# A change to a kernel

A Trainium2 kernel in raw Bass. Each change is traced through the code before it is run; then its result is given, and at the end why.

## The inputs

From the reference program:

~~~python
D_MODEL = 2048
BATCH = 1
SEQ = 256
DEPTH = 1
BLOCK = 128
N_BRANCH = 4
BRANCH_W = D_MODEL // 4
A_HEADS = 4
A_HD = BRANCH_W // (2 * A_HEADS)
B_WIDTH = BRANCH_W
B_BLOCKS = 8
B_CONV = 4
B_C = 8.0
C_HEADS = 4
C_HD = BRANCH_W // C_HEADS
D_HEADS = 8
D_KV = 2
D_GROUP = D_HEADS // D_KV
D_HD = BRANCH_W // D_HEADS
WINDOW = 128
D_FF = -(-8 * D_MODEL // (3 * 256)) * 256
IN_SIZES = (
    2 * A_HEADS * A_HD, 2 * A_HEADS * A_HD, 2 * A_HEADS * A_HD,
    B_WIDTH, B_WIDTH,
    C_HEADS * C_HD, C_HEADS * C_HD, C_HEADS * C_HD, C_HEADS,
    D_HEADS * D_HD, D_KV * D_HD, D_KV * D_HD,
    N_BRANCH * D_MODEL,
)
IN_COLS = sum(IN_SIZES)
RMS_EPS = 1e-6
NEG_INF = -1e30
BLK = 128
EPS = 1e-6
NEG = -1e30
TINY = 1e-30
FORCE = 1e4
A_DILATIONS = (1, 4, 16)
A_WINDOWS = (128, 512, 2048)
A_GROUPS = 3
A_HD_2 = 128
B_HEADS = 16
B_KV = 2
B_REP = B_HEADS // B_KV
B_HD = 64
CMP_LEN = 32
CMP_STRIDE = 16
CMP_HIDDEN = 128
SLC_LEN = 64
N_SEL = 16
WIN = 512
N_BRANCH_2 = 2
def setup_inputs(seed=0):
    out = dict(first_inputs(seed))
    for name, value in second_inputs(seed + 1).items():
        if name != "x":
            out[name + "_2"] = value
    return out
def setup_inputs(seed=0):
    import zlib
    import numpy as np
    out = dict(_drawn_inputs(seed))
    spreads = {}
    factors = {'b_gate': 5.916,
     'diff_lk1': 2.735,
     'diff_lq2': 2.823,
     'diff_subln': 3.683,
     'lru_ba': 8.0,
     'lru_bx': 8.0,
     'swa_sinks': 8.0,
     'norm_ffn': 2.813,
     'norm_mix_2': 6.435,
     'pe_cmp_k_2': 8.0,
     'norm_x_2': 8.0,
     'norm_mem_2': 8.0,
     'norm_ffn_2': 34.68,
     'norm_final_2': 32.313}
    for name, (base, spread) in spreads.items():
        noise = np.random.default_rng([zlib.crc32(name.encode()), seed]).standard_normal(out[name].shape)
        drawn = base * np.exp(spread * noise) if base else spread * noise
        out[name] = jnp.asarray(drawn.astype(out[name].dtype))
    for name, factor in factors.items():
        out[name] = (out[name] * factor).astype(out[name].dtype)
    return out
~~~

## The kernel

This version passes the check below. Parts that the changes do not touch are left out, as marked.

~~~python
from contextlib import ExitStack, contextmanager
from collections import defaultdict
import math
import numpy as np
import concourse.bass as bass
from concourse import mybir
F32 = mybir.dt.float32
BF16 = mybir.dt.bfloat16
F32R = mybir.dt.float32r
I32 = mybir.dt.int32
U32 = mybir.dt.uint32
ALU = mybir.AluOpType
ACT = mybir.ActivationFunctionType
AX = mybir.AxisListType
P = 128
D = 2048
T = 256
KC = D // P
# ... lines 19 to 26 left out
N_KEYS = 128
TOPK = 16
HALF = N_KEYS // 2
# ... lines 30 to 32 left out
for _name, _w in (
    ("norm_mix", KC), ("norm_ffn", KC), ("norm_final", KC), ("norm_mix_2", KC), ("norm_x_2", KC),
    ("norm_mem_2", KC), ("norm_ffn_2", KC), ("norm_final_2", KC), ("b_gate", 64), ("conv_w", 16),
# ... lines 36 to 45 left out
def weight_stream():
# ... lines 47 to 81 left out
    for half in range(2):
        e = half * HALF
        s.append((f"u{half}", HALF // 8, [("expert_u_2", e + k, 8, full) for k in range(8)]))
        rows(f"v{half}", "expert_v_2", e, HALF)
# ... lines 86 to 131 left out
LOOP_COUNTS = {
# ... lines 133 to 137 left out
    "PE v0": {"begun": 8, "got xkl_ready": 4},
# ... lines 139 to 141 left out
    "ACT ffn": {"hi": 8, "got land0": 1, "got land1": 1, "got land2": 1, "got land3": 1, "gate_ready": 2, "got scaled": 2},
# ... lines 143 to 145 left out
    "ACT v0": {"hi": 8, "got land0": 1, "got land1": 1, "got land2": 1, "got land3": 1, "xkh_ready": 4},
# ... lines 147 to 149 left out
    "DVE ffn": {"lo": 8, "got land0": 1, "got land1": 1, "got land2": 1, "got land3": 1, "got gate_ready": 2, "free_v0": 1, "free_v1": 1, "scaled": 2, "dve": 2, "free_v4": 1, "free_v5": 1},
# ... lines 151 to 153 left out
    "DVE v0": {"lo": 8, "got land0": 1, "got land1": 1, "got land2": 1, "got land3": 1, "xkl_ready": 4, "got xkh_ready": 4},
# ... lines 155 to 157 left out
def build(nc, dram, out):
# ... lines 159 to 162 left out
    with ctx:
        S = {}
# ... lines 165 to 177 left out
        sem("top_m", "top_e", "idx_ready", "lr_ready", "er_ready", "oh_ready", "g1_staged", "g1_out0", "g1_out1", "g1_in0", "g1_in1", "gbuf_free", "w1_free", "lam_a", "lam_b", "early_ready", "masks_free", "out_ready", "y_ready", "xkh_ready", "xkl_ready", "kv2_ready")
        sem("raw_hi", "raw_lo", "scaled", "sq_sum", "sq_added", "gains_ready", "spread", "a_ready", "gg_in", "rs_done", "nq_ready")
        def sb(name, shape, dt=F32):
            return ctx.enter_context(nc.sbuf_tensor(name, shape, dt))
        def place(name, rest, period):
            skip = (rest - nc.sbuf_base) % period
# ... lines 184 to 189 left out
        place("raw", 0, 128)
        xh, xl = x2[:, :, 0, :], x2[:, :, 1, :]
        raw = sb("raw", [P, RING, D])
        wh = sb("wh", [P, 4, HW], F32R)
        wl = sb("wl", [P, 4, HW], F32R)
        par = sb("par", [P, N_PARAMS])
        ident = sb("ident", [P, P])
        ones = sb("ones", [P, P])
        nd_causal = sb("nd_causal", [P, 2, T])
        nd_cmp = sb("nd_cmp", [P, 2, C_CMP])
# ... lines 200 to 206 stand in the diff
        small = sb("small", [P, 64])
        nmax = sb("nmax", [P, 8])
        ssum = sb("ssum", [P, 8])
        rinv = sb("rinv", [P, 8])
        arena0 = nc.sbuf_base + (192 - nc.sbuf_base) % 256
        arena_bytes = (nc.sbuf_usable_end - arena0) // 64 * 64 - 64
        def at(name, kb, shape, dt=F32):
            size = int(np.prod(shape[1:])) * (2 if dt == BF16 else 4)
            assert kb * 1024 + size <= arena_bytes, (name, kb, size, arena_bytes)
            return nc.alloc_sbuf_tensor_at(name, shape, dt, offset=arena0 + int(kb * 1024))
# ... lines 217 to 224 left out
        aa = at("aa", 16, [P, 4, T])
# ... lines 226 to 231 left out
        qs = at("qs", 48, [P, 3, T])
# ... lines 233 to 242 left out
        vt = at("vt", 80, [P, T])
# ... lines 244 to 275 left out
        memT = at("memT", 32, [P, KC, T])
        sq_m = [at("sq_m0", 0, [P, 8, T]), at("sq_m1", 58, [P, 8, T])]
        qx = at("qx", 48, [P, 4, T])
        vt2 = at("vt2", 81, [P, T])
        kx = at("kx", 56, [P, 4, T])
        vx = at("vx", 60, [P, 4, 2, P])
        yx = at("yx", 64, [P, 4, T])
        ag = at("ag", 0, [P, HALF, T])
        e1t = rstd
        e2t = at("e2t", 64, [P, T])
        g_t = at("g_t", 65, [P, T])
# ... lines 287 to 293 stand in the diff
        keysT = at("keysT", 82, [P, 2, P])
        qt = at("qt", 40, [P, 2, 2, T])
        svs = at("svs", 48, [P, 8, 4 * P])
        sv2 = at("sv2", 64, [P, 4, P])
        vtop = at("vtop", 66, [P, 4, TOPK])
        itop = at("itop", 66.25, [P, 4, TOPK], U32)
        itf = at("itf", 66.5, [P, 4, TOPK])
        ctop = at("ctop", 66.75, [P, 2, TOPK])
        cidx = at("cidx", 67, [P, 2, TOPK], U32)
        cij = at("cij", 67.25, [P, 2, 2, TOPK], U32)
# ... lines 304 to 328 left out
        ROUTE_ROW = 32
# ... lines 330 to 373 left out
        def _(pe):
# ... lines 375 to 402 left out
            def awake(n, b, row=xh[:, 15, :]):
                reserve(b)
                for _ in range(n):
                    mm(reg(b), row[:, 0:P], row, start=True, stop=True)
            def awake_till_std(count, row, b=7):
                awake(8, b, row)
                pe.wait_ge(S["rs_std"], count)
                awake(38, b, row)
            def tile_T(b, reader="a", x_h=xh, x_l=xl, spare=None, spare_at=1, between=None):
                reserve(b)
                o = reg(b)
                for kc0 in range(0, KC, 8):
                    if between is not None and kc0 == 8:
                        between()
                    j = high()
                    for kc in range(kc0, kc0 + 8):
                        quarter(kc)
                        c = slice(kc % 8 * P, (kc % 8 + 1) * P)
                        begin(mm(o, wh[:, j, c], x_h[:, kc, :], start=kc == 0, stop=False), kc % 8 == 0)
                        mm(o, wh[:, j, c], x_l[:, kc, :], start=False, stop=False)
                    if spare is not None and kc0 == 8 * spare_at:
                        reserve(spare)
                        wide(j, spare)
                    low()
                    for kc in range(kc0, kc0 + 8):
                        c = slice(kc % 8 * P, (kc % 8 + 1) * P)
                        m = mm(o, wl[:, j, c], x_h[:, kc, :], start=False, stop=kc == KC - 1)
                m.then_inc(*k.up(f"full_{reader}{b}"))
                fresh.clear()
            def tile_pair(banks, readers):
                reserve(*banks)
                base = k.at("begun")
                slot = [(k.n["begun"] + u) % 4 for u in range(4)]
                for q in range(4):
                    pe.wait_ge(*k.next("raw_hi"))
                    for t, b in enumerate(banks):
                        u = 2 * t + q // 2
                        if q % 2 == 0:
                            pe.wait_ge(S["hi"], base + u + 1)
                            pe.wait_ge(S["lo"], base + u + 1)
                        for kc in range(4 * q, 4 * q + 4):
                            c = slice(kc % 8 * P, (kc % 8 + 1) * P)
                            begin(mm(reg(b), wh[:, slot[u], c], xh[:, kc, :], start=kc == 0, stop=False), kc == 0 and t == 0)
                            mm(reg(b), wl[:, slot[u], c], xh[:, kc, :], start=False, stop=False)
                for q in range(4):
                    pe.wait_ge(*k.next("raw_lo"))
                    for t, b in enumerate(banks):
                        u = 2 * t + q // 2
                        for kc in range(4 * q, 4 * q + 4):
                            c = slice(kc % 8 * P, (kc % 8 + 1) * P)
                            m = mm(reg(b), wh[:, slot[u], c], xl[:, kc, :], start=False, stop=kc == KC - 1)
                            begin(m, (t, kc) in ((1, 4), (1, 12), (1, 13)))
                        if q == 3:
                            m.then_inc(*k.up(f"full_{readers[t]}{b}"))
            def turn_V(taken, b, vt=vt):
                reserve(taken, b)
                for i in range(2):
                    m = nc.tensor.transpose(ps[:, b, i * P:(i + 1) * P], vt[:, i * P:(i + 1) * P], ident[:])
                m.then_inc(*k.up(f"full_a{b}"))
            def parts_T(parts, spare=None):
                kc = 0
                for b, y0, nk in parts:
                    reserve(b)
                    o = reg(b)
                    for n in range(nk):
# ... lines 468 to 472 left out
                        if spare is not None and kc == 1:
                            reserve(spare)
                            wide(j, spare)
# ... lines 476 to 480 left out
            def fill_mix(n, q, spare=None):
                if q == 0:
                    pe.wait_ge(S["y_ready"], {1: 4, 0: 8, 2: 12, 3: 16}[n])
                parts_T([(b, Y_AT[n], 4) for b in mix_banks(n, q)], spare)
# ... lines 485 to 508 left out
            def residual(name, n):
                rows(True, False)
                rows(False, False)
                if n > 4:
                    with k.loop(name, pe, n // 4 - 1):
                        for _ in range(4):
                            rows(False, False)
                rows(False, False)
                rows(False, True)
# ... lines 518 to 548 left out
            def staged(*banks):
                reserve(*banks)
# ... lines 551 to 597 left out
            for h in range(4):
# ... lines 599 to 604 left out
                turn_V(0, 4)
                tile_T(0)
                fill_gate(4 * h)
                staged(0)
                for m in range(2):
                    qk(2 + m, qs[:, 0], ks[:, 0], 64 * m, 64 * m + 64)
# ... lines 611 to 615 left out
                staged(2, 4)
# ... lines 617 to 628 left out
            for h in range(4):
# ... lines 630 to 634 left out
                turn_V(0, 4)
# ... lines 636 to 647 left out
                staged(0)
                pe.wait_ge(*k.next("cum_ready"))
                qk(2, qs[:, 0], ks[:, 0], more=less_cum)
# ... lines 651 to 655 left out
                staged(2, 4)
# ... lines 657 to 661 left out
            for pair in range(4):
                tile_T(0)
                if pair == 0:
                    turn_V(1, 4)
                fill_gate(4 * pair)
                staged(0)
                for hh in range(2):
                    qk(2 + hh, qs[:, 0], ks[:, 1 + pair // 2], 64 * hh, 64 * hh + 64)
# ... lines 670 to 674 left out
                staged(2, 3, 4)
# ... lines 676 to 694 left out
            residual("out", KC)
            marks["ffn"] = k.n["full_v4"], k.n["full_v5"]
            tile_pair((2, 3), "vv")
            tile_T(6, "v")
            tile_T(7, "v", spare=0, between=lambda: sum_added(1, 1))
# ... lines 700 to 704 left out
            residual("down", FT)
# ... lines 706 to 717 left out
            def dil_values(hh):
                staged(7, 3, 4)
                reserve(6)
                for g in range(3):
                    m = pv_T(ps[:, 6, 0:T], lambda kt: vs[:, 3 * hh + g, kt, :], g, g == 0, g == 2)
                m.then_inc(*k.up("full_v6"))
            for n in range(12):
                h, g = n // 3, n % 3
                if n:
                    tile_T(n % 2)
                if h and g == 1:
                    dil_turn()
                if n:
                    staged(1 - n % 2)
                    qk(2 + (n - 1) % 3, qs[:, (n - 1) % 3], ks[:, (n - 1) % 3])
# ... lines 733 to 743 stand in the diff
            marks["last_scores"] = k.n["full_v4"]
            tile_T(1)
            tile_T(0)
            dil_turn()
            tile_T(1)
            dil_values(1)
            turn_V(0, 5)
            tile_T(0)
            tile_T(1)
            turn_V(0, 5)
# ... lines 754 to 797 left out
            for pair in range(8):
# ... lines 799 to 805 left out
                staged(0)
                reserve(6, 7)
                for hh in range(2):
                    for i in range(2):
                        m = mm(ps[:, 6 + hh, i * 16:i * 16 + C_CMP], qs[64 * hh:64 * hh + 64, 0, i * P:(i + 1) * P],
                               kcd[64 * hh:64 * hh + 64, g, 0:C_CMP], start=True, stop=True)
                    m.then_inc(*k.up(f"full_v{6 + hh}"))
                for hh in range(2):
                    for br in range(2):
                        qk(2 + 2 * hh + br, qs[:, 0], kd[:, br, g], 64 * hh, 64 * hh + 64)
# ... lines 816 to 829 left out
            staged(2, 3, 4, 5, 7)
# ... lines 831 to 834 left out
                marks["up_b", u] = k.n[f"full_v{UP_BANKS[u % 2][1]}"]
            pe.wait_ge(S["y_ready"], 28)
            k.n["got y_ready"] = 28
            fill_up(0)
            fill_up(1)
            tile_T(1)
            tile_T(0)
            fill_up(2)
            tile_T(1)
            tile_T(0)
# ... lines 845 to 853 stand in the diff
            tile_T(1)
            sum_quarter(7, tmp, 9)
            tile_T(0)
            tile_T(1)
            tile_T(0)
            tile_T(1)
            turn_V(0, 7)
            normed_x()
            tile_T(0, "a", yh, yl)
            turn_V(1, 7, vt2)
# ... lines 864 to 867 left out
            def cross_values(pair):
                staged(2 + 2 * pair, 3 + 2 * pair, 7, 2)
# ... lines 870 to 878 left out
            staged(1)
# ... lines 880 to 884 left out
            staged(1)
# ... lines 886 to 888 left out
            turn_V(0, 7)
            pe.wait_ge(*k.next("normed"))
            turn_probs([2, 3], 4)
            turn_V(1, 2, vt2)
            cross_values(1)
            awake(12, 0)
            residual("xo", 4)
# ... lines 896 to 898 left out
            def keys_of(h):
                reserve(2)
                for i in range(2):
                    for side in range(2):
                        c = (2 * i + side) * P
                        m = mm(ps[:, 2, c:c + P], qt[:, h % 2, side, i * P:(i + 1) * P], keysT[:, side, :],
                               start=True, stop=True)
                m.then_inc(*k.up("full_a2"))
                marks["keys", h] = k.n["full_a2"]
            def route(n):
                b = 2 + n % 4
                pe.wait_ge(*k.next("oh_ready"))
                pe.wait_ge(*k.next("lr_ready"))
                reserve(b)
                for s in range(4):
                    m = mm(ps[:, b, s * P:(s + 1) * P], oh_l[:, n % 2, s, :], oh_g[:, n % 2, s, :], start=True, stop=True)
                    if s == 2:
# ... lines 916 to 928 stand in the diff
                if c == ROUTE_ROW - 2:
                    pe.wait_ge(*k.next("idx_ready"))
                    for n, src in enumerate((etab[:, :, 0, :], etab[:, :, 1, :], wts[:])):
                        reserve(3 + n)
# ... lines 933 to 942 stand in the diff
            with k.loop("u1", pe, 7):
                for b in range(8):
                    tile_T(b % 2)
            residual("v1", HALF)
            sum_squares()
        @block.scalar
        def _(act):
            k = Counts("ACT", S, found)
            f = nc.scalar.activation
            def own():
                act.wait_ge(*k.own())
            def take(b):
                act.wait_ge(S[f"full_a{b}"], k.at(f"free_a{b}", 1))
            def flag(key):
                own()
                f(small[:, 60:61], ones[:, 0:1], ACT.Copy).then_inc(*k.up(key))
            def half(free=False, width=HW):
                u = k.n["hi"]
                ring = u // 2 % RING
                if u % 2 == 0:
                    act.wait_ge(*k.next(f"land{ring}", 16))
                if not free and u >= 4:
                    hold(act, S["begun"], k.at("hi", -2))
                c = u % 2 * HW
                f(wh[:, u % 4, 0:width], raw[:, ring, c:c + width], ACT.Copy).then_inc(*k.up("hi"))
            def split(free=False, width=HW):
                half()
                half(free, width)
            def done(b, meanwhile=None):
                half()
                if meanwhile is not None:
                    meanwhile()
                take(b)
                half(True)
# ... lines 977 to 996 left out
            def early_rows(src):
                act.wait_ge(*k.next("early_ready"))
                for j in range(2):
                    xsplit(src, j, k.at("hi", -4))
            def residual(src, name, n, more=True, between=None, early=False):
                act.wait_ge(*k.next("src_ready"))
                if not early:
                    for j in range(2):
                        xsplit(src, j, k.at("hi", -4))
                if between is not None:
                    for j in range(n - 4):
                        split()
                        xsplit(src, 2 + j, k.at("hi", -3))
                        between(j)
                elif n > 4:
                    with k.loop(name, act, n // 4 - 1) as i:
                        for j in range(4):
                            split()
                            xsplit(src, i * 4 + (2 + j), k.at("hi", -3))
                for j in range(2):
                    split()
                    xsplit(src, n - 2 + j, k.at("hi", -3))
                if more:
                    split()
            def norm(src, arrived=None, parts=True, hi="raw_hi"):
                for q in range(4):
# ... lines 1023 to 1025 left out
                    elif q < len(arrived):
# ... lines 1027 to 1037 left out
            def evac(b, dst, scale=None):
                take(b)
                src = ps[:, b, 0:T]
                if scale is None:
                    f(dst, src, ACT.Copy).then_inc(*k.up(f"free_a{b}"))
                else:
                    f(dst, src, ACT.Copy, scale=scale).then_inc(*k.up(f"free_a{b}"))
# ... lines 1045 to 1054 left out
            def probs_out(maps, n_blocks=3, banks=(2, 3, 4, 5)):
                for m in maps:
                    b = banks[m]
                    take(b)
# ... lines 1059 to 1079 left out
            def lru_gate(ct):
                act.wait_ge(*k.next("gg_in"))
                f(gg[:, ct, :], gg[:, ct, :], ACT.Gelu_apprx_tanh).then_inc(*k.up("act"))
                for b, dst, bias in ((2, rr, "ba"), (3, ii, "bx")):
                    take(b)
# ... lines 1085 to 1098 left out
            def lru_decays():
                act.wait_ge(*k.next("lam_b"))
                own()
                for ct in range(4):
                    f(aa[:, ct, :], rr[:, ct, :], ACT.Exp, scale=small[:, ct:ct + 1]).then_inc(*k.up("act"))
# ... lines 1104 to 1115 left out
            for h in range(4):
                done(0)
                evac(0, vt[:])
# ... lines 1119 to 1121 left out
                evac(1, qs[:, 0], 64.0 ** -0.5)
                evac(4, flat(vs[:, h % 2]))
# ... lines 1124 to 1126 left out
                evac(0, ks[:, 0])
# ... lines 1128 to 1134 left out
            for h in range(4):
# ... lines 1136 to 1138 left out
                evac(0, vt[:])
                if h == 0:
                    take(7)
                    f(narrow[0:4, :], ps[0:4, 7, 0:T], ACT.Copy).then_inc(*k.up("free_a7"))
                done(1)
                evac(1, qs[:, 0], 128.0 ** -0.5)
                evac(4, flat(vs[:, h % 2]))
# ... lines 1146 to 1153 left out
                evac(0, ks[:, 0])
# ... lines 1155 to 1166 left out
            evac(1, vt[:])
# ... lines 1168 to 1174 left out
            for pair in range(4):
                done(0)
                evac(0, qs[:, 0], 64.0 ** -0.5)
                if pair == 0:
                    evac(4, flat(vs[:, 0]))
# ... lines 1180 to 1184 left out
            for q in range(4):
                for t in range(4):
                    gate(3, 4 * q + t)
                if q == 3:
                    early_rows(mix1)
# ... lines 1190 to 1199 left out
            residual(mix1, "out", KC, early=True)
# ... lines 1201 to 1213 left out
            for n in range(2):
                act.wait_ge(*k.next("scaled"))
                silu(n)
            def unit_turn(i, last=False):
                for n in range(2):
                    half()
                    act.wait_ge(*k.next("scaled"))
                    half(True)
                    silu(n)
                    if last and n == 1:
                        early_rows(hidT)
# ... lines 1225 to 1228 left out
            residual(hidT, "down", FT, early=True)
# ... lines 1230 to 1237 left out
            act.wait_ge(*k.next("rs_var"))
            f(r_one[64:128], r_one[0:64], ACT.Sqrt).then_inc(*k.up("act"))
            own()
            f(r_one[0:64], r_one[0:64], ACT.Sqrt).then_inc(*k.up("rs_std"))
            for q in range(4):
                c = slice(4 * q, 4 * q + 4)
                act.wait_ge(*k.next("tmp_ready"))
                f(xh[:, c, :], tmp[:, c, :], ACT.Copy).then_inc(*k.up("raw_hi"))
            def dil_exps():
                act.wait_ge(*k.next("scored"))
# ... lines 1248 to 1261 stand in the diff
            def spread(b, dst):
                for g in range(2):
                    for h in range(2):
                        last = f(dst[64 * h:64 * h + 64, g, :], ps[64 * g:64 * g + 64, b, 0:T], ACT.Copy)
                        last.then_inc(*k.up(f"free_a{b}" if g + h == 2 else "act"))
            done(0)
            act.wait_ge(S["full_v4"], marks["last_scores"])
            spread(0, kcx[:, 0])
            dil_exps()
            done(1)
# ... lines 1272 to 1276 left out
            evac(0, vt[:])
# ... lines 1278 to 1280 left out
            evac(5, flat(vs[:, 0]))
            done(0)
            evac(0, vt[:])
            done(1)
            spread(1, kd[:, 1])
            evac(5, flat(vs[:, 1]))
            def gate_of(dst, b):
                f(dst, ps[:, b, 0:T], ACT.Sigmoid).then_inc(*k.up(f"free_a{b}"))
            def hidden(kv):
                take(5)
                f(hid_c[:, kv, :], ps[:, 5, 0:2 * C_CMP], ACT.Gelu_apprx_tanh).then_inc(*k.up("free_a5"))
                flag("cmp_hid")
            take(7)
# ... lines 1294 to 1297 left out
            take(7)
# ... lines 1299 to 1308 left out
            def nsa_out():
                probs_out([0, 1, 2, 3])
                take(7)
# ... lines 1312 to 1319 left out
            for pair in range(8):
                done(0)
                evac(0, qs[:, 0], 64.0 ** -0.5)
# ... lines 1323 to 1329 left out
                take(0)
# ... lines 1331 to 1366 left out
                c = slice(4 * q, 4 * q + 4)
                act.wait_ge(*k.next("tmp_ready"))
                f(dst[:, c, :], tmp[:, c, :], ACT.Copy).then_inc(*k.up("xh_ready"))
            for j in (14, 15):
                done(1 - j % 2)
                gate_of(gate_b(j), 1 - j % 2)
                if j == 14:
                    act.wait_ge(S["mem_in"], 16)
                for q in (2 * j - 28, 2 * j - 27):
                    squared(q, memT, sq_m[q // 2])
# ... lines 1377 to 1383 stand in the diff
                up_done(u)
            def memory_high(row):
                if row in (1, 3, 5, 7):
                    high_part(row // 2, xh)
            residual(mix2, "out2", KC, between=memory_high, early=True)
            for q in range(4):
                act.wait_ge(*k.next("h_ready"))
                squared(q, hT, tmp[:, 8 * (q // 2):8 * (q // 2) + 8, :])
            split(True)
# ... lines 1393 to 1396 left out
            evac(0, kx[:, 0])
            done(1)
            evac(1, kx[:, 1])
            deviation()
            done(0)
            evac(0, kx[:, 2])
            done(1)
            evac(1, kx[:, 3])
            high_part(0, yh)
            done(0)
            evac(0, vt[:])
            high_part(1, yh)
            done(1)
            evac(1, vt2[:])
            high_part(2, yh)
            evac(7, flat(vx[:, 0]))
            high_part(3, yh)
            done(0)
            evac(0, qx[:, 0], 128.0 ** -0.5)
            evac(7, flat(vx[:, 1]))
            done(1)
            evac(1, qx[:, 1], 128.0 ** -0.5)
            done(0)
            evac(0, qx[:, 2], 128.0 ** -0.5)
            done(1, lambda: head_exps(0))
            evac(1, qx[:, 3], 128.0 ** -0.5)
            done(0)
            evac(0, vt[:])
            probs_out([0, 1], 4)
            done(1, lambda: head_exps(2))
            evac(1, vt2[:])
            evac(7, flat(vx[:, 2]))
            probs_out([2, 3], 4)
            evac(2, flat(vx[:, 3]))
            residual(yx, "xo", 4)
            norm(hT)
            def keys_out(h):
                take(2)
# ... lines 1435 to 1442 stand in the diff
                act.wait_ge(*k.next("er_ready"))
                for s in range(4):
                    o = oh_g[:, n % 2, s, :]
                    f(o, o, ACT.Copy, scale=g_t[:, 4 * n + s:4 * n + s + 1]).then_inc(*k.up("act" if s < 3 else "lr_ready"))
            def stage_out(n):
                b, turn = 2 + n % 4, n // 4
                if n % 4 == 0 and turn >= 2:
                    act.wait_ge(S[f"g1_out{turn % 2}"], 16 * (turn // 2))
                act.wait_ge(S[f"free_v{b}"], marks["route", n])
                take(b)
                f(stage[:, turn % 2, :, 4 * (n % 4):4 * (n % 4) + 4],
                  ps[:, b, :].rearrange("p (s e) -> p e s", s=4)[:, HALF:2 * HALF, :], ACT.Copy)\
                    .then_inc(*k.up(f"free_a{b}"))
                if n % 4 == 3:
                    flag("g1_staged")
            for c in range(ROUTE_ROW):
                b = c % 2
                done(b)
                f(ag[:, c, :], ps[:, b, 0:T], ACT.Gelu_apprx_tanh).then_inc(*k.up(f"free_a{b}"))
                if c == 0:
                    keys_out(7)
                if c == ROUTE_ROW - 3:
                    act.wait_ge(*k.next("top_m"))
                    f(wts[:], wts[:], ACT.Exp).then_inc(*k.up("top_e"))
            flag("a_ready")
            weigh_hots(0)
            weigh_hots(1)
# ... lines 1470 to 1486 stand in the diff
            for turn in range(2):
                act.wait_ge(S[f"g1_out{turn}"], 16 * 8)
            def gated_rows(last=False):
                for j in range(8):
                    b = j % 2
                    if last and j == 7:
                        early_rows(ag)
                    done(b)
                    act.wait_ge(*k.next("gate_free"))
# ... lines 1496 to 1500 left out
            residual(ag, "v1", HALF, more=False, early=True)
            norm(hT, parts=False)
        @block.vector
        def _(dve):
# ... lines 1505 to 1508 left out
            def take(b):
                dve.wait_ge(S[f"full_v{b}"], k.at(f"free_v{b}", 1))
            def flag(key):
                own()
                v.memset(small[:, 63:64], 0.0).then_inc(*k.up(key))
# ... lines 1514 to 1516 left out
            def half(width=HW):
                u = k.n["lo"]
                ring = u // 2 % RING
                if u % 2 == 0:
                    dve.wait_ge(*k.next(f"land{ring}", 16))
                dve.wait_ge(S["hi"], k.at("lo", 1))
                c = u % 2 * HW
                v.tensor_tensor(wl[:, u % 4, 0:width], raw[:, ring, c:c + width], wh[:, u % 4, 0:width].bitcast(F32),
                                ALU.subtract).then_inc(*k.up("lo"))
            def split(width=HW):
                half()
                half(width)
# ... lines 1529 to 1533 left out
            def early_rows(src):
                for j in range(2):
                    xsplit(src, j)
            def residual(src, name, n, more=True, between=None, early=False, halves=()):
                flag("src_ready")
                if not early:
                    for j in range(2):
                        xsplit(src, j)
                if between is not None:
                    for j in range(n - 4):
                        split()
                        xsplit(src, 2 + j)
                        between(j)
                elif n > 4:
                    with k.loop(name, dve, n // 4 - 1) as i:
                        for j in range(4):
                            split()
                            xsplit(src, i * 4 + (2 + j))
                for j in range(2):
                    split()
                    xsplit(src, n - 2 + j)
                if more:
                    split()
                for b in range(8):
                    take(b)
                    h = hT[:, 2 * b:2 * b + 2, :]
                    v.tensor_tensor(h, h, ps[:, b, :].rearrange("p (a t) -> p a t", a=2),
                                    ALU.add).then_inc(*k.up(f"free_v{b}"))
                    if b % 2:
                        flag("h_ready")
                    if b in halves:
                        half()
            def norm(src, gain, dst=None, each=None, hi="raw_hi", lo="raw_lo"):
                if dst is None and hi == "raw_hi":
                    split()
                take(0)
# ... lines 1570 to 1579 left out
                for q in range(4):
# ... lines 1581 to 1588 left out
                    elif dst is src:
# ... lines 1590 to 1597 left out
            def score(m, mask, slope_col):
                take(2 + m)
# ... lines 1600 to 1609 left out
            def take_y(b, n, lo=0):
                take(b)
# ... lines 1612 to 1642 left out
            def conv(ct):
                b = 4 * (ct % 2)
                take(b)
# ... lines 1646 to 1654 left out
                                       ALU.mult, ALU.add).then_inc(*k.up("conv_ready"))
            def gate_row(ct):
                b = 4 * (ct % 2) + 1
                take(b)
                v.tensor_tensor(gg[:, ct, :], ps[:, b, 0:T], rstd[:], ALU.mult).then_inc(*k.up(f"free_v{b}"))
                flag("gg_in")
            split()
            split()
            take(7)
            v.tensor_scalar(rstd[:], ps[:, 7, 0:T], 1.0 / D, EPS, ALU.mult, ALU.add).then_inc(*k.up("free_v7"))
# ... lines 1665 to 1673 stand in the diff
                split()
                gate_row(ct)
                if ct < 3:
                    for q in (2 * ct - 2, 2 * ct - 1):
                        dve.wait_ge(*k.next("xh_ready"))
                        for kc in range(4 * q, 4 * q + 4):
                            v.scalar_tensor_tensor(xl[:, kc, :], nq[q % 2][:, kc % 4, :], p_col("norm_mix", kc),
                                                   xh[:, kc, :].bitcast(F32), ALU.mult, ALU.subtract)                                .then_inc(*k.up("dve" if kc % 4 < 3 else "xl_ready"))
            def lru_input():
                dve.wait_ge(*k.next("lru_exp"))
                step(v.tensor_tensor(ii[:], ii[:], xc[:], ALU.mult))
                step(v.tensor_tensor(rr[:], aa[:], aa[:], ALU.mult))
                v.scalar_tensor_tensor(rr[:], rr[:], 1.0, tt[:], ALU.add, ALU.mult).then_inc(*k.up("lru_m"))
            def lru_scan():
                dve.wait_ge(*k.next("lru_s"))
                step(v.tensor_tensor(ii[:], ii[:], rr[:], ALU.mult))
                for ct in range(4):
                    v.tensor_tensor_scan(hs[:, ct, :], aa[:, ct, :], ii[:, ct, :], 0.0, ALU.mult,
# ... lines 1692 to 1704 left out
            def mix_in(n, q, meanwhile=None):
# ... lines 1706 to 1708 left out
                if last:
                    early_rows(mix1)
# ... lines 1711 to 1713 left out
                for t, b in enumerate(mix_banks(n, q)):
                    j = 4 * q + t
                    o = mix1[:, j, :] if n == 1 else mtmp1[:]
                    take(b)
# ... lines 1718 to 1725 left out
            def diff_end(h):
                take(6)
# ... lines 1728 to 1739 left out
            def diff_scores(h):
                for m in range(2):
                    score(m, nd_causal[:], slope(SLOPE_A + h))
# ... lines 1743 to 1767 left out
            def fox_scores(h):
                take(2)
# ... lines 1770 to 1779 left out
            for h in range(4):
# ... lines 1781 to 1788 left out
                if h == 0:
                    take(7)
# ... lines 1791 to 1807 left out
                if h == 0:
                    take(7)
# ... lines 1810 to 1841 left out
            for q in range(4):
                if q == 3:
                    flag("early_ready")
# ... lines 1845 to 1856 left out
            def scaled(b, dst):
                take(b)
                v.tensor_tensor(dst, ps[:, b, 0:T], rstd[:], ALU.mult).then_inc(*k.up(f"free_v{b}"))
            residual(mix1, "out", KC, early=True, halves=(3, 7))
# ... lines 1861 to 1871 left out
            take(1)
# ... lines 1873 to 1876 left out
            for n in range(2):
                scaled(2 + 4 * n, gs[:, n, :])
                flag("scaled")
            half()
            for n in range(2):
                scaled(3 + 4 * n, hidT[:, n, :])
# ... lines 1883 to 1886 left out
            def unit_turn(i, last=False):
                for n in range(2):
                    half()
                    scaled(n, gs[:, n, :])
                    flag("scaled")
                    half()
                    half()
                    if last and n == 1:
                        early_rows(hidT)
# ... lines 1896 to 1898 left out
                    scaled(4 + n, hid)
# ... lines 1900 to 1907 left out
            flag("early_ready")
# ... lines 1909 to 1914 left out
            residual(hidT, "down", FT, early=True)
            flag("w1_free")
            split()
            take(0)
# ... lines 1919 to 2004 left out
            take(2)
# ... lines 2006 to 2008 left out
            take(3)
# ... lines 2010 to 2021 left out
            def nsa_scores(pair):
                for hh in range(2):
                    take(6 + hh)
# ... lines 2025 to 2028 left out
                for hh in range(2):
                    for br in range(2):
                        score(2 * hh + br, nd_causal[:], slope(2 * pair + hh + SLOPE_B))
# ... lines 2032 to 2055 left out
            def mixed_a(a):
                dve.wait_ge(*k.next("gate_ready"))
                for t in range(4):
                    b, m = 2 + t, mix2[:, 4 * a + t, :]
                    take(b)
                    v.tensor_tensor(m, reg(b), m, ALU.mult).then_inc(*k.up(f"free_v{b}"))
            def mixed_b(u):
                dve.wait_ge(*k.next("gate_ready"))
                for t, b in enumerate(UP_BANKS[u % 2]):
                    j = 2 * u + t
                    take(b)
# ... lines 2067 to 2098 left out
            def variance():
                take(7)
                v.tensor_scalar(rstd[:], ps[:, 7, 0:T], 1.0 / D, EPS, ALU.mult, ALU.add).then_inc(*k.up("free_v7"))
                flag("rs_var")
            def inverse():
                dve.wait_ge(*k.next("rs_std"))
                step(v.reciprocal(rstd[:], rstd[:]))
            def scaled(q, src, gain):
                for kc in range(4 * q, 4 * q + 4):
                    v.scalar_tensor_tensor(tmp[:, kc, :], src[:, kc, :], p_col(gain, kc), rstd[:],
                                           ALU.mult, ALU.mult).then_inc(*k.up("dve"))
                flag("tmp_ready")
            def low_part(q, hi, lo):
                c = slice(4 * q, 4 * q + 4)
                dve.wait_ge(*k.next("xh_ready"))
# ... lines 2114 to 2120 stand in the diff
                    half()
                    mixed_b(u)
                    half()
# ... lines 2124 to 2140 stand in the diff
            variance()
            split()
            inverse()
            scaled(0, hT, "norm_x_2")
            split()
            scaled(1, hT, "norm_x_2")
            low_part(0, yh, yl)
            split()
            scaled(2, hT, "norm_x_2")
            low_part(1, yh, yl)
            scaled(3, hT, "norm_x_2")
# ... lines 2152 to 2157 left out
            def cross_scored(pair):
                for m in (2 * pair, 2 * pair + 1):
                    take(2 + m)
# ... lines 2161 to 2170 left out
            def cross_out(pair):
                take(6)
# ... lines 2173 to 2185 left out
            residual(yx, "xo", 4)
# ... lines 2187 to 2215 left out
            def search(part, h):
# ... lines 2217 to 2220 left out
                elif part == 1:
                    without8(sv, sv2, vtop, itop, 4)
                elif part == 2:
                    next8(sv2, vtop, itop, 4)
                elif part == 3:
# ... lines 2226 to 2229 left out
                elif part == 4:
                    without8(cand, cand2, ctop, cidx, 2)
                elif part == 5:
# ... lines 2233 to 2239 left out
                elif part == 6:
# ... lines 2241 to 2257 left out
            def weigh(n, rows):
                b = 2 + n % 4
                take(b)
                g = ps[:, b, :].rearrange("p (s e) -> p e s", s=4)
                a = ag[:, 0:rows, 4 * n:4 * n + 4]
                v.tensor_tensor(a, a, g[:, 0:rows, :], ALU.mult).then_inc(*k.up("dve"))
                v.tensor_copy(ag[:, rows:HALF, 4 * n:4 * n + 4], g[:, rows:HALF, :]).then_inc(*k.up(f"free_v{b}"))
# ... lines 2265 to 2272 left out
            for c in range(ROUTE_ROW):
                split()
                if c < ROUTE_ROW - 4:
                    searches(c + 12)
                elif c == ROUTE_ROW - 4:
                    flag("top_m")
                elif c == ROUTE_ROW - 3:
                    dve.wait_ge(*k.next("top_e"))
                    for i in range(2):
                        row = wts[:, i, :].rearrange("p (h s) -> p h s", s=TOPK)
                        total = small[:, 20 + 8 * i:28 + 8 * i]
                        step(v.tensor_reduce(total, row, AX.X, ALU.add))
                        step(v.reciprocal(total, total))
                        step(v.tensor_tensor(row, row, total.unsqueeze(2).to_broadcast([P, 8, TOPK]), ALU.mult))
                    flag("idx_ready")
                elif c == ROUTE_ROW - 1:
                    for n, dst in enumerate((e1t, e2t, g_t)):
                        take(3 + n)
                        v.tensor_copy(dst[:], ps[:, 3 + n, 0:T]).then_inc(*k.up(f"free_v{3 + n}"))
                    own()
                    one_hots(0)
                    one_hots(1)
            dve.wait_ge(*k.next("a_ready"))
            for b in range(2):
                flag("gate_free")
# ... lines 2298 to 2314 stand in the diff
                    b = j % 2
                    half()
                    if last and j == 15:
                        early_rows(ag)
                    half()
                    if j % 8 == 0:
                        dve.wait_ge(*k.next(f"g1_in{j // 8}", 16))
                    dve.wait_ge(*k.next("gate_ready"))
                    a = dyn(ag, i * 16 + j).rearrange("p (k t) -> p k t", t=16)
                    v.tensor_tensor(a, gt3[:, b, :].rearrange("p (k t) -> p k t", t=16),
# ... lines 2325 to 2330 left out
            flag("early_ready")
            gated_rows(3, True)
            residual(ag, "v1", HALF, more=False, early=True)
            norm(hT, "norm_final_2", tmp, "out_ready")
        @block.gpsimd
        def _(pool):
# ... lines 2337 to 2348 left out
            g.iota(nd_causal[:], dist, base=0, channel_multiplier=-1,
                   allow_small_or_imprecise_dtypes=True).then_inc(*k.up("pool"))
            select(nd_causal[:], NEG, 0, [[P, 2], [-1, T]], 1)
# ... lines 2352 to 2372 left out
            pool.wait_ge(S["rs_done"], 1)
# ... lines 2374 to 2393 left out
            g.dma_start(memT[:], dram["mem"]).then_inc(S["mem_in"], 16)
# ... lines 2395 to 2416 left out
def layout(x):
# ... lines 2418 to 2455 left out
    def row(v):
# ... lines 2457 to 2461 left out
    parts = {
        "norm_mix": col(x["norm_mix"][0]), "norm_ffn": col(x["norm_ffn"][0]), "norm_final": col(x["norm_final"]),
        "norm_mix_2": col(x["norm_mix_2"][0]), "norm_x_2": col(x["norm_x_2"][0]),
        "norm_mem_2": col(x["norm_mem_2"][0]), "norm_ffn_2": col(x["norm_ffn_2"][0]),
        "norm_final_2": col(x["norm_final_2"]), "b_gate": col(x["b_gate"][0]),
        "conv_w": col(x["lru_conv_w"][0].reshape(-1)), "conv_b": col(x["lru_conv_b"][0]), "ba": col(x["lru_ba"][0]),
        "bx": col(x["lru_bx"][0]), "lambda": col(x["lru_lambda"][0]), "fox_b_f": row(x["fox_b_f"][0]),
        "sinks": row(x["swa_sinks"][0]), "subln": row(x["diff_subln"][0]), "lq1": row(x["diff_lq1"][0]),
        "lk1": row(x["diff_lk1"][0]), "lq2": row(x["diff_lq2"][0]), "lk2": row(x["diff_lk2"][0]),
        "pe_k": pe_cols(x["pe_cmp_k_2"][0]), "pe_v": pe_cols(x["pe_cmp_v_2"][0]),
        "slopes": row(np.concatenate([alibi(4), alibi(8), alibi(12), alibi(16)])),
# ... lines 2473 to 2487 left out
~~~

## The check

Each version is built for the chip and then run in the instruction-level simulator with its race detector on. The run must end, and the outputs must be finite and agree with the reference within bounds. A version can fail by a data race, a semaphore race, a deadlock, NaN or inf, wrong values, a read of memory that it has not written, or a refusal by the build. The simulator fills memory that was never written with NaN and refuses most reads of bytes that still belong to an earlier tile.

## Change 1, to the kernel above

~~~diff
--- before.py
+++ after.py
@@ -200,7 +200,6 @@
         ok_cmp = sb("ok_cmp", [P, 2, C_CMP])
         iota = sb("iota", [P, P])
         place("xk", 64, 128)
-        xk0 = nc.sbuf_base
         xkh = sb("xkh", [P, 2, T], F32R)
         xkl = sb("xkl", [P, 2, T], F32R)
         rstd = sb("rstd", [P, T])
@@ -287,7 +286,7 @@
         oh_l = at("oh_l", 66, [P, 2, 4, P])
         oh_g = at("oh_g", 70, [P, 2, 4, P])
         stage = at("stage", 74, [P, 2, HALF, 16])
-        gt_row = nc.alloc_sbuf_tensor_at("gt_row", [P, 2, T], F32, offset=xk0)
+        gt_row = nd_causal
         gbuf = at("gbuf", 64, [P, 2, 16, P])
         gt3 = at("gt3", 80, [P, 2, T])
         g1 = nc.dram_tensor("g1", (16, P, HALF * 16), F32, kind="Internal").ap()
@@ -733,11 +732,13 @@
                 if n:
                     tile_T(1 - n % 2)
                 else:
-                    tile_pair((0, 1), "aa")
+                    tile_pair((2, 3), "aa")
+                    tile_T(0)
                 if h and g == 1:
                     dil_values((h - 1) % 2)
-                turn_V(n % 2, 5)
-                tile_T(n % 2)
+                turn_V(n % 2 if n else 2, 5)
+                if n:
+                    tile_T(n % 2)
             tile_T(0)
             staged(1)
             qk(4, qs[:, 2], ks[:, 2])
@@ -845,9 +846,8 @@
             fill_up(3)
             for u in range(4, 8):
                 fill_up(u)
-                if u == 4:
+                if u == 5:
                     sum_quarter(7, sq_m[0], 6)
-            awake(22, 6)
             residual("out2", KC)
             normed_x()
             tile_T(0)
@@ -916,13 +916,16 @@
                         m.then_inc(*k.up(f"full_a{b}"))
                 m.then_inc(*k.up(f"full_v{b}"))
                 marks["route", n] = k.n[f"full_v{b}"]
-            tile_pair((0, 1), "aa")
+            tile_pair((4, 5), "aa")
             for h in range(1, 8):
                 tile_T(0, spare=7 if h == 1 else None)
                 tile_T(1)
                 keys_of(h - 1)
             for c in range(HALF):
-                tile_T(c % 2, spare=7 if c == 1 else None)
+                def routes():
+                    for t in range(2):
+                        route(2 * (c - ROUTE_ROW) + t)
+                tile_T(c % 2, spare=7 if c == 1 else None, between=routes if c == HALF - 1 else None)
                 if c == 0:
                     staged(1)
                     keys_of(7)
@@ -933,10 +936,8 @@
                         for i in range(2):
                             m = nc.tensor.transpose(ps[:, 3 + n, i * P:(i + 1) * P], src[:, i, :], ident[:])
                         m.then_inc(*k.up(f"full_v{3 + n}"))
-                if c >= ROUTE_ROW:
-                    for t in range(2):
-                        route(2 * (c - ROUTE_ROW) + t)
-            awake(24, 7)
+                if ROUTE_ROW <= c < HALF - 1:
+                    routes()
             residual("v0", HALF)
             for b in range(8):
                 tile_T(b % 2, spare=None if b else 7)
@@ -1248,14 +1249,15 @@
                 exps([0, 1, 2], joint=True)
             for n in range(12):
                 h, g = n // 3, n % 3
-                done(n % 2)
-                evac(n % 2, vt[:])
+                b_v, b_q = (n % 2, 1 - n % 2) if n else (2, 3)
+                done(b_v)
+                evac(b_v, vt[:])
                 if h and g == 0:
                     dil_exps()
                 if h and g == 1:
                     probs_out([0, 1, 2], banks=(7, 3, 4))
-                done(1 - n % 2)
-                evac(1 - n % 2, qs[:, g], 128.0 ** -0.5)
+                done(b_q)
+                evac(b_q, qs[:, g], 128.0 ** -0.5)
                 evac(5, flat(vs[:, 3 * (h % 2) + g]))
                 done(n % 2)
                 evac(n % 2, ks[:, g])
@@ -1377,7 +1379,7 @@
             flag("gate_ready")
             up_done(3)
             for u in range(4, 8):
-                if u == 5:
+                if u == 6:
                     deviation()
                 if u == 7:
                     early_rows(mix2)
@@ -1435,8 +1437,9 @@
                 f(svs[:, h, :], ps[:, 2, :], ACT.Copy).then_inc(*k.up("free_a2"))
             for h in range(8):
                 for side in range(2):
-                    done(side)
-                    evac(side, qt[:, h % 2, side])
+                    b = side if h else 4 + side
+                    done(b)
+                    evac(b, qt[:, h % 2, side])
                 if h:
                     keys_out(h - 1)
             def weigh_hots(n):
@@ -1470,17 +1473,25 @@
             for c in range(ROUTE_ROW, HALF):
                 i, b = c - ROUTE_ROW, c % 2
                 t = 8 * (i + 1)
-                done(b)
+                if c == HALF - 1:
+                    half()
+                    for n in (2 * i, 2 * i + 1):
+                        stage_out(n)
+                    early_rows(ag)
+                    take(b)
+                    half(True)
+                else:
+                    done(b)
                 act.wait_ge(*k.next("gate_free"))
                 f(gt_row[:, b, 0:t], ps[:, b, 0:t], ACT.Gelu_apprx_tanh).then_inc(*k.up("act" if t < T else f"free_a{b}"))
                 if t < T:
                     f(ag[:, c, t:T], ps[:, b, t:T], ACT.Gelu_apprx_tanh).then_inc(*k.up(f"free_a{b}"))
                 flag("gate_ready")
-                for n in (2 * i, 2 * i + 1):
-                    stage_out(n)
-                    if n + 2 < 64:
+                if c < HALF - 1:
+                    for n in (2 * i, 2 * i + 1):
+                        stage_out(n)
                         weigh_hots(n + 2)
-            residual(ag, "v0", HALF)
+            residual(ag, "v0", HALF, early=True)
             for q in range(4):
                 act.wait_ge(*k.next("h_ready"))
             split(True)
@@ -1665,9 +1676,9 @@
             flag("rs_var")
             dve.wait_ge(*k.next("rs_std"))
             step(v.reciprocal(rstd[:], rstd[:]))
-            flag("rs_done")
             conv(0)
             gate_row(0)
+            flag("rs_done")
             for ct in range(1, 4):
                 split()
                 conv(ct)
@@ -2114,7 +2125,8 @@
                 v.tensor_tensor(lo[:, c, :], tmp[:, c, :], hi[:, c, :].bitcast(F32),
                                 ALU.subtract).then_inc(*k.up("xl_ready"))
             for u in range(3, 8):
-                if u == 5:
+                if u == 6:
+                    flag("early_ready")
                     variance()
                 if u == 7:
                     early_rows(mix2)
@@ -2124,17 +2136,13 @@
                 else:
                     split()
                     mixed_b(u)
-                if u == 6:
-                    flag("early_ready")
-                if u == 5:
-                    inverse()
-                if u >= 5:
-                    scaled(u - 5, memT, "norm_mem_2")
             def memory_low(row):
                 if row == 0:
-                    scaled(3, memT, "norm_mem_2")
-                elif row in (2, 4, 6, 8):
+                    inverse()
+                if row in (2, 4, 6, 8):
                     low_part(row // 2 - 1, xh, xl)
+                if row in (0, 2, 4, 6):
+                    scaled(row // 2, memT, "norm_mem_2")
             residual(mix2, "out2", KC, between=memory_low, early=True)
             split()
             split()
@@ -2298,17 +2306,23 @@
             for c in range(ROUTE_ROW, HALF):
                 i = c - ROUTE_ROW
                 t = 8 * (i + 1)
-                split()
+                half()
+                if c < HALF - 1:
+                    half()
                 for n in (2 * i, 2 * i + 1):
                     weigh(n, c)
                     if n + 2 < 64:
                         one_hots(n + 2)
+                if c == HALF - 1:
+                    flag("early_ready")
+                    early_rows(ag)
+                    half()
                 dve.wait_ge(*k.next("gate_ready"))
                 own()
                 v.tensor_tensor(ag[:, c, 0:t], ag[:, c, 0:t], gt_row[:, c % 2, 0:t], ALU.mult).then_inc(*k.up("gate_free"))
             for b in range(2):
                 flag("gbuf_free")
-            residual(ag, "v0", HALF)
+            residual(ag, "v0", HALF, early=True)
             split()
             def gated_rows(i, last=False):
                 for j in range(16):
~~~

### Trace

1. Hunks in order.
- `xk0` is removed, and `gt_row` becomes `nd_causal` (same `[P, 2, T]` F32).
- PE dilated n = 0: the pair goes to banks 2,3, then `tile_T(0)`, then `turn_V(2, 5)`.
- PE: `sum_quarter(7, sq_m[0], 6)` moves from u=4 to u=5, and `awake(22, 6)` is removed.
- PE product keys: `tile_pair((4, 5), "aa")`. The last `routes()` goes inside tile c=63, and `awake(24, 7)` is removed.
- ACT dilated: banks 2,3 for n=0. `deviation` moves to u=6. ACT queries: banks 4,5 for h=0. ACT c=63 is reordered with `early_rows(ag)`, and the v0 residual becomes early.
- DVE: `rs_done` moves after `gate_row(0)`. `early_ready`, `variance`, `inverse` and `scaled` are moved around u=6 and `memory_low`. c=63 is reordered, and v0 becomes early.

2. `gt_row` over `nd_causal`. Pool writes the mask once, and DVE reads it in `score` up to the last `nsa_scores`. The new writer is ACT at c ≥ 32, after out2, xo and the whole key search. DVE's later `h_ready` flags, which ACT awaits in `norm(hT)`, stand between. `cross_scored` shows no mask in its printed lines. The move also frees `xkh`, which `early_rows(ag)` now writes while gate rows are live. Shape and dtype agree, and no further reader of the mask is printed.

3. Dilated n=0. Let the pair own halves B..B+3.
- ACT `done(2)`: half B+4 holds for begun ≥ B+2, reached in the low sweep at (1,4). Then `take(2)` and half B+5.
- PE `tile_T(0)` needs exactly B+4 and B+5, so nothing waits in a circle.
- `turn_V(2, 5)` reserves bank 2, so it waits for `evac(2, vt[:])`.
- `done(3)` gives B+6 and B+7 for n=1's `tile_T(1)`.
- Is `qs[:, 0]`, now taken from bank 3, ordered before n=1's `qk(2, ...)`? `staged(0)` reserves bank 0, whose release is `evac(0, ks[:, 0])`. That is a later instruction of ACT than the qs evacuation, and the Trainium skill's PSUM page gives ScalarE a strict FIFO queue. The code relies on the same property where only the fourth op raises `xl_ready`. This one is covered.
- A middle trip, n=5, keeps banks 1,0,1 as before, and so does n=11.

4. Memory norm.
- PE finishes the sum in bank 7 after `fill_up(5)`. DVE takes bank 7 at u=6 before `mixed_b(6)`, and ACT runs `deviation` at u=6. Whether `UP_BANKS` holds bank 7 is in left-out lines.
- `early_ready` at u=6 comes after mix2 rows 0 and 1 were made at u=0. ACT uses it at u=7.
- `memory_low`: row 0 does inverse and scaled 0. Row 2 does low 0 and scaled 1, row 4 low 1 and scaled 2, row 6 low 2 and scaled 3, row 8 low 3.
- ACT `memory_high` converts parts 0..3 at rows 1, 3, 5, 7. Part q is scaled at row 2q, high at 2q+1, low at 2q+2, with no reversed wait.

5. `rs_done` now follows `gate_row(0)`. Its consumer is `pool.wait_ge(S["rs_done"], 1)`. It still fires once, and `rstd` is ready earlier. What Pool supplies to `conv(0)` is not printed. The `xh_ready` waits, where a dependence on Pool would come back, stand after the flag.

6. Last trip c=63, tile X with halves 2X, 2X+1.
- PE: the first half starts, then `routes()` runs routes 62 and 63 in banks 4 and 5. They need `oh_ready` and `lr_ready` for 62 and 63, produced in DVE's and ACT's c=62 trip. Banks 4,5 last held routes 58,59, which c=61 released.
- ACT: half 2X+4 holds for begun ≥ 2X+2, which is tile X's second half and comes after the routes. Nothing in the routes needs that half, so there is no cycle.
- `stage_out(62)` and `stage_out(63)` wait for DVE `weigh`. DVE's half 2X+4 needs hi ≥ 2X+5, just issued by ACT.
- DVE then flags `early_ready` (through `own()`) after both weighs have covered all 256 columns of rows 0 and 1. The early split reads final values.
- ACT then takes bank 1 and writes half 2X+5 into the slot of 2X+1, after the tile is full.
- The gate product touches row 63 only, and `src_ready` follows it. `weigh_hots` goes to 63 in trip 62, so no count is lost. First trip c=32 runs routes 0 and 1 after the tile, as before.
- The removed `awake` calls carried a reserve and matmuls with no increment, so no other wait counts on them.

7. Product keys, h=0. Let the pair own halves B..B+3. ACT's order is half B+4, `take(4)`, half B+5, `evac(4, qt[:, 0, 0])`, half B+6, `take(5)`, half B+7, `evac(5, qt[:, 0, 1])`. PE's order is pair, `tile_T(0, spare=7)`, `tile_T(1)`, `keys_of(0)`, and the last reads `qt[:, 0, side, ...]` for both sides.
What makes PE wait for the two evacuations?
- Formerly they released banks 0 and 1, and `tile_T(0)` and `tile_T(1)` begin with `reserve(b)` on those banks. The evacuations now increment `free_a4` and `free_a5`. The tiles reserve 0, 1 and the spare 7, and `keys_of` reserves 2. None is bank 4 or 5.
- Indirect order through `hi`: `tile_T(1)` uses halves B+6 and B+7, so PE sees at most hi = B+8. Half B+6 stands after `evac(4)`, which covers side 0. Half B+7 stands before `evac(5)`, so side 1 is not covered.
- Through `lo`: DVE's half B+7 waits only for hi ≥ B+8, the same point.
- Through bank 2: its last printed user is residual "xo", released by DVE before these queries. `keys_out` has not yet run for h=0.

So the ACT write of `qt[:, 0, 1]` and the PE read in `keys_of(0)` have no wait between them.

8. Contrast at h=2: `keys_of(1)` reads `qt[:, 1]`, filled from banks 0 and 1 at h=1. The tiles of h=2 reserve those banks first. At c=0 the code writes `staged(1)` before `keys_of(7)`, because only `tile_T(0)` lies between. The trip h=1 has no such line for banks 4 and 5. The gap is confined to `keys_of(0)`, side 1.

9. Can a later event hide it? Routes reserve bank 5 much later. In time, the evacuation probably ends while PE is still in `tile_T(1)`, so the values might be right, yet only by timing. A race detector that follows waits sees a write and a read on two engines with no order. The bodies of `reserve`, `high` and `low` are left out. By their printed uses they concern the named banks and the halves.

10. Weighing: the c=63 reordering, the early split, the mask reuse and the dilated start all close. The unordered read of `qt[:, 0, 1]` in `keys_of(0)` exists on every schedule and comes before the c=63 code. The forecast is a data race reported between ACT's evacuation of bank 5 and PE's key matmul.

Verdict before the run: it fails with a data race (chance of passing: 10 in 100).

### Result

The version failed with a data race.

~~~text
RaceCondition: Single-core race (core 0)
READ(qt_126) without proper synchronization with prior op WRITE(qt_126) which is Activation instruction #1547, but this READ is only synchronized with Activation instructions through #1546.
Prior Instruction I-26220 : ACT Activation wait:S[full_a5]>=26 out=[dt.float32@qt_126_set+256:[[1024, 128], [1, 256]]] in=[dt.float32@ps_set+2560:[[4096, 128], [1, 256]], 0, 1, 0] func=ActivationFunctionType.Copy  update:S[free_a5]++1
Current Instruction I-17162 :  PE Matmult out=[dt.float32@ps_set+1152:[[4096, 128], [1, 128]]] in=[dt.float32@keysT_125_set+128:[[256, 128], [1, 128]], dt.float32@qt_126_set+256:[[1024, 128], [1, 128]]] start_tensor_calc=True stop_tensor_calc=True tile_size=(128, 128) tile_position=(0, 0) 
~~~

## Trying a fix

Step 7 found this. `qt_126_set+256` is `qt[:, 0, 1]`, written from bank 5 (`ps_set+2560`), whose release `free_a5` PE never awaits; `ps_set+1152` is `keys_of(0)`, side 1. A repair must reserve bank 5 before that read, after `tile_T(1)`.

~~~diff
--- before.py
+++ after.py
@@ -921,4 +921,6 @@
                 tile_T(0, spare=7 if h == 1 else None)
                 tile_T(1)
+                if h == 1:
+                    staged(5)
                 keys_of(h - 1)
             for c in range(HALF):
~~~

`staged(5)` makes PE wait for `evac(5, qt[:, 0, 1])`, as `staged(1)` does before `keys_of(7)`. ACT needs only the pair and the starts of the next two tiles to reach that evacuation, all earlier on PE, so no circle arises. Bank 4's evacuation comes earlier on ACT. The dilated start is covered by `staged(0)`. The remaining risk is a later fault at c=63 or in the memory norm that this race hid, and left-out lines in `reserve`. Chance of passing: 82 in 100.

The patched version passed the check.

The run confirms that waiting for bank 5 closes the race and that none was hidden behind it; the patched version was not run on a chip. It cures the fault, adds only needed order and gives up no part of the change. "PE never awaits" is too strong: `reserve(3 + n)` covers bank 5 later, after the read. "must reserve" is too: a direct wait on `free_a5` would serve. The try also asks too much of PE when it names the starts of the next two tiles. Counted as in steps 3 and 7, ACT's half B+6 holds for begun ≥ B+4, the pair's own fourth start, and half B+7 follows `take(5)`, so `evac(5)` needs nothing of PE beyond the pair; the absence of a circle stands. The forecast leaned on `reserve`, whose body is left out.

## Why change 1 failed

The deciding rule, from the Trainium skill's overview page, is that engines synchronise only through semaphores. Before the change the pair used banks 0 and 1, so the `reserve(b)` at the start of the two following tiles also waited for the query copies. A chip lacks the order in the failing version too. Wrong values there were not run, and the time spent in `tile_T(1)` may often hide them.

The trace in hindsight. The forecast of a data race was right, and step 7 decided it, with its count that half B+7 stands before `evac(5)` and that side 0 is covered.

The patched version keeps the mask reuse, the moved norm, the dilated start and the c=63 order, so the doubts closed in steps 2 to 6 hold in the simulator. The dilated start needed no wait of its own on bank 3: `staged(0)` covers that read through ACT's order, as step 3 argued.

Steps 4, 5 and 9 rested partly on left-out lines: `UP_BANKS`, Pool's code and the body of `reserve`.

To carry over. When a tile moves to other PSUM banks, check whether the old bank's next reserve was also the only wait ordering the evacuated SBUF copy before its reader on the tensor engine.
